# A change to a kernel

A Trainium2 kernel in raw Bass. Each change is traced through the code before it is run; then its result is given, and at the end why.

## The inputs

From the reference program:

~~~python
D_MODEL = 1024
BATCH = 1
SEQ = 512
DEPTH = 1
N_HEADS_A = 8
HEAD_DIM = 64
N_KV_GROUPS = 2
Q_PER_GROUP = N_HEADS_A // N_KV_GROUPS
D_ATTN = N_HEADS_A * HEAD_DIM
D_KV = N_KV_GROUPS * HEAD_DIM
CMP_BLOCK = 32
CMP_STRIDE = 16
CMP_HIDDEN = 256
SLC_BLOCK = 64
N_SELECT = 16
N_LOCAL = 2
WINDOW = 512
Q_CHUNK = 128
ATTN_SCALE = HEAD_DIM ** -0.5
NEG = -1e30
FORCE_SCORE = 1e4
D_RNN = D_MODEL
N_RNN_BLOCKS = 16
RNN_BLOCK = D_RNN // N_RNN_BLOCKS
CONV_WIDTH = 4
LRU_C = 8.0
D_FF = 4 * D_MODEL
EPS = 1e-6
IN_SIZES = (D_ATTN, D_KV, D_KV, D_KV, D_KV, D_KV, D_KV, N_HEADS_A * 3, D_RNN, D_RNN, D_MODEL, D_MODEL)
IN_SPLITS = tuple(int(v) for v in np.cumsum(IN_SIZES)[:-1])
D_IN = int(sum(IN_SIZES))
FOURIER_WIDTH = D_MODEL // 2
FOURIER_GROUPS = 4
FOURIER_GROUP_CH = FOURIER_WIDTH // FOURIER_GROUPS
SSM_WIDTH = D_MODEL // 2
SSM_GROUP_CH = 16
SSM_GROUPS = SSM_WIDTH // SSM_GROUP_CH
SSM_STATE = 64
DT_MIN = 1e-3
DT_MAX = 1e-1
N_BRANCHES = 2
MOE_GROUPS = 8
def setup_inputs(seed=0):
    out = dict(first_inputs(seed))
    for name, value in second_inputs(seed + 1).items():
        if name != "x":
            out[name + "_2"] = value
    return out
def setup_inputs(seed=0):
    import zlib
    import numpy as np
    out = dict(_drawn_inputs(seed))
    spreads = {}
    factors = {'norm1_w': 3.29,
     'cmp_pos_k': 8.0,
     'lru_b_a': 8.0,
     'lru_b_i': 8.0,
     'mix_norm_g_2': 3.502,
     'ssm_A_re_2': 8.0,
     'ffn_norm_g_2': 3.037,
     'router_group_b_2': 4.107,
     'router_expert_b_2': 6.521,
     'final_norm_g_2': 2.838}
    for name, (base, spread) in spreads.items():
        noise = np.random.default_rng([zlib.crc32(name.encode()), seed]).standard_normal(out[name].shape)
        drawn = base * np.exp(spread * noise) if base else spread * noise
        out[name] = __import__('jax').numpy.asarray(drawn.astype(out[name].dtype))
    for name, factor in factors.items():
        out[name] = (out[name] * factor).astype(out[name].dtype)
    return out
~~~

## The kernel

This version passes the check below. Parts that the changes do not touch are left out, as marked.

~~~python
import math
from contextlib import ExitStack
import numpy as np
import concourse.bass as bass
from concourse import mybir
F32 = mybir.dt.float32
I32 = mybir.dt.int32
U32 = mybir.dt.uint32
ACT = mybir.ActivationFunctionType
ALU = mybir.AluOpType
AX = mybir.AxisListType
P = 128
# ... lines 13 to 60 left out
        before = self.taken[b]
# ... lines 62 to 65 left out
    def ap(self, *name):
        b = self.at[name][0]
        return self.ps[:, 512 * b:512 * b + 512]
# ... lines 69 to 71 left out
    def free(self, *name):
        b, _, _, n = self.at[name]
        return self.s_free[b], n
# ... lines 75 to 85 left out
        self.before = {}
        self.ended = {}
        n = {}
        latest = {}
        for name, slot in plan:
# ... lines 91 to 103 left out
def program(nc, A, out):
    with ExitStack() as ctx:
# ... lines 106 to 108 left out
        def S(name):
            if name not in sems:
                sems[name] = ctx.enter_context(nc.semaphore(name))
            return sems[name]
        def dram(n, shape):
            return nc.dram_tensor(n, shape, F32).ap()
# ... lines 115 to 117 left out
        yo_d = dram("yo_d", (512, 512))
# ... lines 119 to 126 left out
        X = al(4, 1024)
# ... lines 128 to 132 left out
        H = al(8, 512)
# ... lines 134 to 181 left out
        halfb, sp, nab, z2, m4sp = small(16), small(8), small(8), small(8), small(8)
# ... lines 183 to 221 left out
        U = view(zone, 14336, 32, 64)
        Sp = view(zone, 16384, 2, 32, 64)
        Vf = view(WR[2], 0, 4, 4, 256)
        YS = view(zone, 4096, 32, 64)
        yT = view(zone, 0, 4, 512)
# ... lines 227 to 283 left out
        W = Slots(plan)
        tokens = ck("tok").rearrange("p (a b) -> p a b", a=2)
        EW = [A[n].rearrange("e (p t) n -> e p (t n)", p=P) for n in ("eg", "eu", "ed")]
        def loaded(*name):
            slot, n = W.at[name]
            return S(f"w{slot}"), n
        def slot(*name):
            return SLOT[W.at[name][0]]
        T = Psum(PS, [S(f"full{b}") for b in range(8)], [S(f"free{b}") for b in range(8)])
        def open_tile(pe, name, b, shares=1, table=T):
            b, before = table.new(name, b, shares)
            if before:
                pe.wait_ge(table.s_free[b], before)
            return PS[:, 512 * b:512 * b + 512]
        def tensor_program(pe):
            def chain(out, pieces, name, table=T):
                for k, (lhsT, rhs) in enumerate(pieces):
                    ins = pe.matmul(out, lhsT, rhs, start=k == 0, stop=k == len(pieces) - 1)
                ins.then_inc(table.f(*name), 1)
            def turned(n, i, src, banks):
                for h in range(2):
                    o = open_tile(pe, ("T", n, i, h), banks[h])
# ... lines 306 to 324 left out
            def dense(tile, name, m, b, shares=1):
                o = open_tile(pe, tile, b, shares)
                if m % 4 == 0:
                    pe.wait_ge(*loaded(name, m // 4))
# ... lines 329 to 347 left out
            pe.wait_ge(*loaded("winF", 0))
# ... lines 349 to 354 left out
            pe.wait_ge(*loaded("winN", 0))
# ... lines 356 to 360 left out
            def dense_steps(tile, name, m):
                o = open_tile(pe, tile, next_bank())
                pe.wait_ge(*loaded(name, m // 4))
# ... lines 364 to 394 left out
            def compress():
                for kv in range(2):
                    yield 1
                    w1 = view(slot("cw1", kv), 0, 16, 256)
                    pe.wait_ge(*loaded("cw1", kv))
# ... lines 400 to 495 left out
            def any_bank():
                ring[0] += 1
                return (ring[0] - 1) % 8
            pe.wait_ge(*loaded("mya", 0))
# ... lines 500 to 505 left out
            for m in range(8):
                w, at_ = slot("myr", m // 4), 1024 * (m % 4)
                o = open_tile(pe, ("yr", m), any_bank())
                pe.wait_ge(*loaded("myr", m // 4))
# ... lines 510 to 513 left out
            for i in range(4):
                for nh in range(2):
                    o = open_tile(pe, ("wo1", i, nh), nh)
                    if i == 0:
                        pe.wait_ge(*loaded("wo1", nh))
                    for k in range(8):
                        if i and nh == 0 and k == 4:
                            pe.wait_ge(*T.free("wo1", i - 1, 0))
                            pe.wait_ge(*T.free("wo1", i - 1, 1))
                            turned(1, i - 1, X, (2, 3))
                        ins = pe.matmul(o, MG1[:, k, 128 * i:128 * i + 128], wo[nh][:, k, :], start=k == 0, stop=k == 7)
                    ins.then_inc(T.f("wo1", i, nh), 1)
            for nh in range(2):
                W.ended[("wo1", nh)] = ("wo1", 3, nh)
            ring[0] = 4
            pe.wait_ge(*loaded("m1", 0))
            half_tile(1, ("m1", 0), "m1", 0, 0, any_bank())
            for nh in range(2):
                pe.wait_ge(*T.free("wo1", 3, nh))
            turned(1, 3, X, (2, 3))
            half_tile(1, ("m1", 1), "m1", 1, 0, any_bank())
            half_tile(1, ("m1", 0), "m1", 0, 1)
            half_tile(1, ("m1", 1), "m1", 1, 1)
            def mlp_in():
                yield 2
                for m in range(2, 32):
                    dense(("m1", m), "m1", m, any_bank())
                    yield 1
            def ssm():
                yield from pause(8)
                flat = BB.rearrange("p a b c -> p a (b c)")
                for c in range(8):
                    mb = MB2[c % 2]
                    o1 = open_tile(pe, ("mb", c, 0), any_bank())
                    o2_ = open_tile(pe, ("mb", c, 1), any_bank())
# ... lines 549 to 557 left out
                    for q in range(4):
                        gg = 4 * c + q
                        o = open_tile(pe, ("z", gg), any_bank())
                        cols = slice(16 * gg, 16 * gg + 16)
# ... lines 562 to 577 left out
            for s_ in range(7):
                pe.wait_ge(*loaded("m2", s_))
                w = view(slot("m2", s_), 0, 4, 1024)
# ... lines 581 to 589 left out
                W.ended[("m2", s_)] = s_
# ... lines 591 to 593 left out
            pe.wait_ge(*loaded("m2", 7))
            pe.wait_ge(S("ht"), 32)
            w = view(slot("m2", 7), 0, 4, 1024)
# ... lines 597 to 604 left out
            W.ended[("m2", 7)] = 7
            mix_norm(1)
            ring[0] = 0
            pe.wait_ge(*loaded("z2", 0))
            half_tile(2, ("z2", 0), "z2", 0, 0, any_bank())
            mix_norm(2)
            half_tile(2, ("z2", 1), "z2", 1, 0, any_bank())
            half_tile(2, ("z2", 2), "z2", 2, 0, any_bank())
            mix_norm(3)
            half_tile(2, ("z2", 3), "z2", 3, 0, any_bank())
            for m in range(4):
                half_tile(2, ("z2", m), "z2", m, 1)
            for m in range(4, 8):
                dense(("z2", m), "z2", m, any_bank())
            for ri, name in enumerate(("mbr", "mbi")):
                w = view(slot(name, 0), 0, 32, 128)
                pe.wait_ge(*loaded(name, 0))
                pe.wait_ge(S("u2"), 128)
                for g8 in range(4):
                    o = open_tile(pe, ("v", ri, g8), any_bank(), 2)
                    for q in range(8):
                        g = 8 * g8 + q
                        ins = pe.matmul(o[:, 64 * q:64 * q + 64], w[:, g, :], U[:, g, :], start=True, stop=True)
                    ins.then_inc(T.f("v", ri, g8), 1)
                W.ended[(name, 0)] = ("v", ri, 3)
            for m in range(4, 8):
                pe.wait_ge(*T.free("z2", m))
            for i in range(4):
                for gp in range(2):
                    o = open_tile(pe, ("vf", i, gp), any_bank())
                    for q in range(2):
                        ins = pe.matmul(o[:, 256 * q:256 * q + 256], ufT[:, 2 * gp + q, 128 * i:128 * i + 128], ck("cs"), start=True, stop=True)
                    ins.then_inc(T.f("vf", i, gp), 1)
# ... lines 638 to 687 stand in the diff
            for m in range(4):
# ... lines 689 to 700 stand in the diff
            pe.wait_ge(*loaded("wo2", 1))
            wo = [view(slot("wo2", nh), 0, 8, 512) for nh in range(2)]
            rw = RW.rearrange("p (a b) -> p a b", a=8)
            def project(i, nh, ks):
# ... lines 705 to 712 left out
            def turn(i, nh):
                pe.wait_ge(*T.free("wo2", i, nh))
                for part in ((0,), (1, 2))[nh]:
                    o = open_tile(pe, ("xr2", i, part), (2, 3, 7)[part])
                    for n, k in enumerate(TURNS[part]):
                        ins = pe.transpose(o[:, 128 * n:128 * n + 128], X[:, i, 128 * k:128 * k + 128], ident)
                    ins.then_inc(T.f("xr2", i, part), 1)
            def logits(i, nh):
# ... lines 721 to 723 left out
                for part in ((0,), (1, 2))[nh]:
                    pe.wait_ge(*T.free("xr2", i, part))
                for k in range(4 * nh, 4 * nh + 4):
                    ins = pe.matmul(T.ap("lg", i)[:, 0:72], H[:, k, 128 * i:128 * i + 128], rw[:, k, :], start=k == 0, stop=k == 7)
# ... lines 728 to 779 left out
            W.ended[("wo2", 0)] = ("wo2", 3, 0)
            W.ended[("wo2", 1)] = ("wo2", 3, 1)
# ... lines 782 to 796 left out
            for q in range(PAIRS):
                pe_pair(pe, T, q, lambda n: loaded("ex", 6 * q + n), lambda n: slot("ex", 6 * q + n), any_bank, ("gather", q % 2, 16 * ((q + 1) // 2)))
                if q == 0:
                    o = open_tile(pe, ("wtab",), any_bank())
# ... lines 801 to 804 left out
                for n in range(6):
                    W.ended[("ex", 6 * q + n)] = (("g", q), ("g", q), ("u", q), ("u", q), ("d", q, 1), ("d", q, 1))[n]
            pe_spread(pe, PAIRS - 1, any_bank)
# ... lines 808 to 814 left out
        def pe_spread(pe, q, bank):
# ... lines 816 to 818 left out
            for i in range(4):
                for nh in range(2):
                    o = open_tile(pe, ("sp", q, i, nh), bank())
                    pe.matmul(o, OH[q - WIDE][:, i, :], YE[:, 512 * nh:512 * nh + 512], start=True, stop=True).then_inc(T.f("sp", q, i, nh), 1)
        def pe_pair(pe, table, q, ready, weight, bank, gathered):
            x = XT
            if table is R_pair or q:
                g = XG[gathered[1]].rearrange("p (b a) -> p b a", b=8)
                pe.wait_ge(S(f"{gathered[0]}{gathered[1]}"), gathered[2])
                for hf in range(2):
                    o = open_tile(pe, ("xt", q, hf), bank(), 1, table)
# ... lines 830 to 832 left out
            for mat, name in enumerate(("g", "u")):
                o = open_tile(pe, (name, q), bank(), 1, table)
# ... lines 835 to 847 left out
            o = open_tile(pe, ("at", q), bank(), 1, table)
# ... lines 849 to 854 left out
            if q == PAIRS - 1:
                both = [open_tile(pe, ("d", q, nh), bank(), 1, table) for nh in range(2)]
# ... lines 857 to 868 left out
            for nh in range(2):
                o = open_tile(pe, ("d", q, nh), bank(), 1, table)
# ... lines 871 to 877 left out
        PTN = [(q, kb) for q, (i, jp, ty) in enumerate(QUADS) for kb in range(i + 1)]
        PTC = {t: c for c, t in enumerate(PTN)}
        def scalar_program(act):
            def square(src, scratch, total, sem):
                act.activation(scratch, src, ACT.Square, scale=1.0 / 32, accum_out=total).then_inc(S(sem), 1)
            def turn_out(n, i, gain):
                act.wait_ge(*T.full("T", n, i, 1))
                for k in range(4):
                    ins = act.activation(H[:, 4 + k, 128 * i:128 * i + 128], T.ap("T", n, i, 1)[:, 128 * k:128 * k + 128], ACT.Copy,
                                         scale=gain[:, 4 + k:5 + k])
                ins.then_inc(T.s("T", n, i, 1), 1)
            def copy(name, dst, src=None):
                act.wait_ge(*T.full(*name))
                act.activation(dst, T.ap(*name) if src is None else src, ACT.Copy).then_inc(T.s(*name), 1)
            act.dma_start(SMt, A["sm"]).then_inc(S("const"), 16)
            act.dma_start(CKt, A["ck"]).then_inc(S("const"), 16)
            act.wait_ge(S("x0"), 16)
            act.activation(norm_w[:, 0:1], X[:, 0, 0:1], ACT.Sqrt, scale=0.0)
            for i in range(4):
                act.wait_ge(S(f"x{i}"), 16)
                square(X[:, i, :], XN[:, i, :], norm_v[0][:, i:i + 1], "norm_sq")
                act.wait_ge(S("norm_var"), i + 1)
                act.activation(norm_s[0][:, i:i + 1], norm_v[0][:, i:i + 1], ACT.Sqrt).then_inc(S("norm_root"), 1)
                if i == 2:
                    act.wait_ge(S("const"), 32)
                if i > 1:
                    turn_out(0, i - 2, sm("n1"))
            turn_out(0, 2, sm("n1"))
            turn_out(0, 3, sm("n1"))
            for c in range(2):
                act.dma_start(y_d[512 * c:512 * c + 512, :], A["x"]).then_inc(S("y_init"), 16)
            act.wait_ge(S("lam"), 1)
            act.activation(lam_e, nab, ACT.Tanh, scale=1.0 / 16).then_inc(S("lam_tanh"), 1)
            for m in (0, 2):
                copy(("q", m), qT[:, m, :])
            copy(("k", 0), kT[:, 0, :])
            for m in range(4):
                copy(("kc", m), KC[m // 2][0:64, m % 2, :], T.ap("kc", m)[0:64, :])
# ... lines 916 to 924 left out
            def recurrent():
                for half in range(2):
                    for q in range(5):
                        if q < 4:
# ... lines 929 to 932 left out
                            copy(("xr", m), XR[m % 2][:, 3:515])
# ... lines 934 to 987 left out
            def cmp_scores():
                for i in range(4):
                    for h in range(2):
# ... lines 991 to 995 left out
                        if h == 0:
                            copy(("ct", i, 0), PCT[0:31, :, 128 * i:128 * i + 128],
                                 T.ap("ct", i, 0)[0:31, :].rearrange("p (a b) -> p a b", a=4))
            def attention():
# ... lines 1000 to 1011 left out
                for q, (i, jp, ty) in enumerate(QUADS):
# ... lines 1013 to 1017 left out
                    for kb in range(i + 1):
                        c = PTC[(q, kb)]
                        if c % 2 == 0:
                            if c > 1:
                                act.wait_ge(S("pv"), c - 1)
                            copy(("pt", c), PTR[0])
                        yield 1
                        if more and kb == 0:
                            scores(2 * q + 3)
                        yield 1
            def attention_branch():
                yield from compress()
                yield from cmp_scores()
                yield from attention()
            weave(attention_branch(), recurrent())
            act.wait_ge(S("rnn"), 8)
            act.dma_start(X, A["x"].rearrange("(i p) d -> p i d", p=P)).then_inc(S("x0"), 16)
            used = view(zone, 4096, 4, 1024)
            for i in range(4):
                for nh in range(2):
                    act.wait_ge(*T.free("wo1", i, nh))
                square(X[:, i, :], used[:, i, :], norm_v[1][:, i:i + 1], "norm_sq")
                if i:
                    turn_out(1, i - 1, sm("n2"))
            turn_out(1, 3, sm("n2"))
# ... lines 1043 to 1049 left out
            def ssm():
                act.wait_ge(*T.full("wo1", 3, 1))
                act.dma_start(BB.rearrange("p a b c -> p (a b c)"), A["bb"]).then_inc(S("bc"), 16)
                act.dma_start(CC.rearrange("p a b c -> p (a b c)"), A["cc"]).then_inc(S("bc"), 16)
# ... lines 1054 to 1061 left out
                for c in range(8):
                    td, mb, gs, st = TD2[c % 2], MB2[c % 2], slice(4 * c, 4 * c + 4), S(f"st{c % 2}")
# ... lines 1064 to 1069 left out
                    for n in range(2):
                        copy(("mb", c, n), td[:, n, :])
                    act.wait_ge(*T.free("mb", c, 0))
                    act.dma_start(mbr_d[:, gs, :], four(td[:, 0, :])).then_inc(st, 16)
                    act.wait_ge(*T.free("mb", c, 1))
                    act.dma_start(mbi_d[:, gs, :], four(td[:, 1, :])).then_inc(st, 16)
                    act.wait_ge(S("mcm"), c + 1)
                    act.dma_start(mcr_d[:, gs, :], four(mb[:, 0, :])).then_inc(st, 16)
                    act.dma_start(mci_d[:, gs, :], four(mb[:, 1, :])).then_inc(st, 16)
# ... lines 1079 to 1081 left out
                    for q in range(4):
                        gg = 4 * c + q
                        copy(("z", gg), Zt[0:16, 272 * q:272 * q + 272], T.ap("z", gg)[0:16, 0:272])
# ... lines 1085 to 1088 left out
                    act.dma_start(z_d[:, gs, :], Zt[0:16, :].rearrange("p (a b) -> p a b", a=4)).then_inc(st, 16)
                    yield
            weave(mlp_in(), ssm())
            def row_load(name):
                act.dma_start(row, A[name].partition_broadcast(P)).then_inc(S("row"), 16)
# ... lines 1094 to 1097 left out
            def sums(i):
                for nh in range(2):
                    act.wait_ge(*T.free("m2", i, nh))
                    square(X[:, i, 512 * nh:512 * nh + 512], XN[:, i, 512 * nh:512 * nh + 512], half_v[:, 2 * i + nh:2 * i + nh + 1], "half_sq")
# ... lines 1102 to 1104 left out
            def sum_b(i):
                act.wait_ge(S("xb"), i + 1)
                square(X[:, i, :], XN[:, i, :], norm_v[2][:, i:i + 1], "norm_sq")
# ... lines 1108 to 1131 left out
            act.dma_start(RW, A["rw"]).then_inc(S("rw"), 16)
            act.dma_start(RB, A["rb"].partition_broadcast(P)).then_inc(S("rw"), 16)
# ... lines 1134 to 1139 left out
            act.dma_start(u_d.rearrange("(m p) t -> p m t", p=P), usT).then_inc(S("u"), 16)
            act.wait_ge(S("u"), 16)
            uv = u_d.rearrange("(g c) (j k) -> j c g k", c=16, j=8)
            for j in range(8):
                act.dma_start(U[16 * j:16 * j + 16, :, :], uv[j]).then_inc(S("u2"), 16)
            for m in (4, 6):
                copy(("z2", m), ufT[:, m - 4, :])
            for ri in range(2):
                for g8 in range(4):
                    copy(("v", ri, g8), Vp[0:64, ri, 8 * g8:8 * g8 + 8, :],
                         T.ap("v", ri, g8).rearrange("p (a b) -> p a b", a=8)[0:64])
            act.wait_ge(S("m2w"), 7)
            for i in range(4):
                for gp in range(2):
                    copy(("vf", i, gp), Vf[:, i, 2 * gp:2 * gp + 2, :], T.ap("vf", i, gp).rearrange("p (a b) -> p a b", a=2))
# ... lines 1155 to 1169 stand in the diff
                act.wait_ge(S("y_poly"), m + 1)
                act.activation(TM2[m], TM2[m], ACT.Tanh, scale=GELU).then_inc(S("y_tanh"), 1)
            for m in range(4):
                act.wait_ge(*T.full("glu", m))
                act.activation(TM2[m], T.ap("glu", m), ACT.Tanh, scale=0.5).then_inc(T.s("glu", m), 1)
            for m in range(8):
                for n in range(2):
                    act.wait_ge(*T.full("mg2", m, n))
                    if m > 1:
                        act.wait_ge(S("mg2"), m - 1)
                    else:
                        act.wait_ge(S("yglu"), 4)
                    act.activation(TM2[2 * (m % 2) + n], T.ap("mg2", m, n), ACT.Tanh, scale=0.5).then_inc(T.s("mg2", m, n), 1)
            act.activation(norm_w[:, 4:5], ident[:, 0:1], ACT.Sqrt)
            for i in range(4):
                def half_square(nh):
                    act.wait_ge(*T.free("wo2", i, nh))
                    act.activation(squared[nh], X[:, i, 512 * nh:512 * nh + 512], ACT.Square, scale=1.0 / 32,
                                   accum_out=half_v[:, 2 * i + nh:2 * i + nh + 1]).then_inc(S("half_sq"), 1)
                half_square(0)
                copy(("xr2", i, 0), H[:, 0:4, 128 * i:128 * i + 128], T.ap("xr2", i, 0).rearrange("p (a b) -> p a b", a=4))
                half_square(1)
                copy(("xr2", i, 2), H[:, 6:8, 128 * i:128 * i + 128], T.ap("xr2", i, 2)[:, 0:256].rearrange("p (a b) -> p a b", a=2))
# ... lines 1193 to 1195 left out
                act.activation(Z[:, i, :].rearrange("p (b a) -> p b a", b=8), X[:, i, :].rearrange("p (a b) -> p b a", b=8),
# ... lines 1197 to 1220 left out
        def act_end(act):
            act.activation(s5, s5, ACT.Sqrt, scale=0.0)
            for i in range(4):
                act.wait_ge(S("xadd"), 2 * i + 2)
                act.activation(Z[:, i, :], X[:, i, :], ACT.Square, accum_out=v5[:, i:i + 1]).then_inc(S("l_sq"), 1)
            act.wait_ge(S("l_var"), 1)
            act.activation(s5, v5, ACT.Sqrt).then_inc(S("l_root"), 1)
        def vector_program(dve):
# ... lines 1229 to 1241 left out
            def turn_out(n, i, gain):
                dve.wait_ge(*T.full("T", n, i, 0))
                dve.tensor_tensor(H[:, 0:4, 128 * i:128 * i + 128], T.ap("T", n, i, 0).rearrange("p (a b) -> p a b", a=4),
                                  bc(gain[:, 0:4], 2, 128), ALU.mult).then_inc(T.s("T", n, i, 0), 1)
            def copy(name, dst, src=None):
                dve.wait_ge(*T.full(*name))
                dve.tensor_copy(dst, T.ap(*name) if src is None else src).then_inc(T.s(*name), 1)
            for i in range(4):
# ... lines 1250 to 1255 left out
                dve.tensor_scalar(XN[:, i, :], X[:, i, :], r, None, ALU.mult).then_inc(S("xn"), 1)
# ... lines 1257 to 1349 left out
            def compress():
                for kv in range(2):
# ... lines 1352 to 1371 left out
                    if kv == 0:
                        copy(("cmp", 0), kcT, T.ap("cmp", 0)[:, 0:31])
# ... lines 1374 to 1378 left out
            def cmp_scores():
                for i in range(4):
                    for h in range(2):
# ... lines 1382 to 1389 left out
                        after(own(dve.tensor_reduce(st, s3, op=ALU.max, axis=AX.X)))
# ... lines 1391 to 1393 left out
                        after(own(dve.tensor_reduce(st, s3, op=ALU.add, axis=AX.X)))
# ... lines 1395 to 1402 left out
                        if h == 1:
                            copy(("ct", i, 1), PCT[32:63, :, 128 * i:128 * i + 128],
                                 T.ap("ct", i, 1)[0:31, :].rearrange("p (a b) -> p a b", a=4))
            def attention():
                def scores(u):
# ... lines 1408 to 1416 left out
                    after(own(dve.tensor_reduce(mx, both[:, :, 0:nk], op=ALU.max, axis=AX.X)))
# ... lines 1418 to 1432 left out
                for q, (i, jp, ty) in enumerate(QUADS):
# ... lines 1434 to 1437 left out
                    for kb in range(i + 1):
                        c = PTC[(q, kb)]
                        if c % 2 == 1:
                            if c > 1:
                                dve.wait_ge(S("pv"), c - 1)
                            copy(("pt", c), PTR[1])
# ... lines 1444 to 1448 left out
                    if q % 4 == 3:
                        copy(("o", i), attnT[:, :, 128 * i:128 * i + 128], T.ap("o", i).rearrange("p (a b) -> p a b", a=4))
# ... lines 1451 to 1453 left out
                yield from attention()
            weave(attention_branch(), recurrent())
            for n, name in enumerate(("ya", "yr")):
                for m in range(8):
                    g = GT[n][:, m, :]
                    dve.wait_ge(*T.free("gate", 2 * m + n))
                    dve.wait_ge(*T.full(name, m))
                    dve.scalar_tensor_tensor(g, g, 1.0, T.ap(name, m), ALU.add, ALU.mult).then_inc(T.s(name, m), 1)
            dve.wait_ge(S("x0"), 32)
            for i in range(4):
                for nh in range(2):
                    xs = X[:, i, 512 * nh:512 * nh + 512]
                    dve.wait_ge(*T.full("wo1", i, nh))
                    dve.scalar_tensor_tensor(xs, T.ap("wo1", i, nh), 0.5, xs, ALU.mult, ALU.add).then_inc(T.s("wo1", i, nh), 1)
                if i:
                    turn_out(1, i - 1, sm("n2"))
# ... lines 1470 to 1514 left out
            lo, hi = slice(0, 64), slice(64, 128)
# ... lines 1516 to 1552 left out
            for ri in range(2):
                own(dve.tensor_copy(BZ[0:64, ri, :], flat[0:64, ri, :]))
                after(own(dve.tensor_copy(BZ[64:128, 2 + ri, :], flat[64:128, ri, :])))
# ... lines 1556 to 1560 left out
            def outer(pw, mat, c, mr, mi):
                gs = slice(4 * c, 4 * c + 4)
                p0 = bc(pw[:, 0, gs, :], 3, 16)
                m0, m1 = bc(mat[:, 0, gs, :], 2, 8), bc(mat[:, 1, gs, :], 2, 8)
# ... lines 1565 to 1608 left out
            def add_m2(i):
                for nh in range(2):
                    xs = X[:, i, 512 * nh:512 * nh + 512]
                    dve.wait_ge(*T.full("m2", i, nh))
                    dve.scalar_tensor_tensor(xs, T.ap("m2", i, nh), norm_r[1][:, i:i + 1], xs, ALU.mult, ALU.add).then_inc(T.s("m2", i, nh), 1)
            def final_norm(i):
# ... lines 1615 to 1621 left out
                dve.scalar_tensor_tensor(X[:, i, :], X[:, i, :], r, row, ALU.mult, ALU.mult).then_inc(S("xb"), 1)
            def mix_norm(i):
# ... lines 1624 to 1630 left out
                dve.tensor_scalar(XN[:, i, :], X[:, i, :], r, None, ALU.mult).then_inc(S("xn"), 1)
# ... lines 1632 to 1651 left out
            for m in (5, 7):
                copy(("z2", m), ufT[:, m - 4, :])
            after(own(dve.tensor_copy(RHO, bc(RHO8, 2, 64))))
            after(own(dve.memset(RHO[:, :, 0], 0.0)))
            for ri in range(2):
                for g8 in range(4):
                    copy(("v", ri, g8), Vp[64:128, ri, 8 * g8:8 * g8 + 8, :],
                         T.ap("v", ri, g8).rearrange("p (a b) -> p a b", a=8)[64:128, :, ::-1])
            for ri in range(2):
                for g8 in range(4):
                    dve.wait_ge(*T.free("v", ri, g8))
# ... lines 1663 to 1665 left out
            gr_, gi_ = Sp[:, 0], Sp[:, 1]
# ... lines 1667 to 1679 left out
            f_, b_ = slice(0, 64), slice(64, 128)
            dve.wait_ge(S("sp_zero"), 2)
            dve.tensor_tensor(gr_[f_, :, 1:64], vr[f_, :, 0:63], vi[f_, :, 0:63], ALU.subtract).then_inc(S("sp"), 1)
            dve.tensor_tensor(gr_[b_, :, 62::-1], vr[b_, :, 0:63], vi[b_, :, 0:63], ALU.subtract).then_inc(S("sp"), 1)
# ... lines 1684 to 1686 left out
            dve.tensor_tensor(gi_[f_, :, 1:64], vr[f_, :, 0:63], vi[f_, :, 0:63], ALU.add).then_inc(S("sp"), 1)
            dve.tensor_tensor(gi_[b_, :, 62::-1], vr[b_, :, 0:63], vi[b_, :, 0:63], ALU.add).then_inc(S("sp"), 1)
            dve.wait_ge(S("sp"), 4)
            for g8 in (1, 3):
                copy(("ys", g8), YS[:, 8 * g8:8 * g8 + 8, :], T.ap("ys", g8).rearrange("p (a b) -> p a b", a=8))
# ... lines 1692 to 1700 stand in the diff
                dve.tensor_tensor(b1, b1, y, ALU.mult).then_inc(S("y_poly"), 1)
                dve.wait_ge(S("y_tanh"), m + 1)
                after(ts(b1, b1, 1.0, 0.5, ALU.add, ALU.mult))
                dve.tensor_tensor(y, b1, y, ALU.mult).then_inc(S("ygelu"), 1)
            for m in range(4):
# ... lines 1706 to 1708 left out
                dve.tensor_tensor(yG[:, m, :].rearrange("p (k j) -> p j k", j=8), b1.rearrange("p (j k) -> p j k", j=8),
                                  yT[:, m, :].rearrange("p (j k) -> p j k", j=8), ALU.mult).then_inc(S("yglu"), 1)
            for m in range(8):
                for n in range(2):
                    x = TM2[2 * (m % 2) + n]
                    dve.wait_ge(*T.free("mg2", m, n))
                    dve.wait_ge(*T.full("mg2", m, 2 + n))
                    dve.scalar_tensor_tensor(x, x, 1.0, T.ap("mg2", m, 2 + n), ALU.add, ALU.mult).then_inc(T.s("mg2", m, 2 + n), 1)
                for n in range(2):
                    dve.wait_ge(*T.free("mg2", m, 2 + n))
                dve.tensor_tensor(MG2[:, m, :], TM2[2 * (m % 2)], TM2[2 * (m % 2) + 1], ALU.add).then_inc(S("mg2"), 1)
# ... lines 1720 to 1725 left out
            def add_rows(i, nh):
                xs = X[:, i, 512 * nh:512 * nh + 512]
# ... lines 1728 to 1742 left out
            def half_turn(i):
                dve.wait_ge(*T.full("xr2", i, 1))
                dve.tensor_copy(H[:, 4:6, 128 * i:128 * i + 128],
                                T.ap("xr2", i, 1)[:, 0:256].rearrange("p (a b) -> p a b", a=2)).then_inc(T.s("xr2", i, 1), 1)
            def choose(i):
# ... lines 1748 to 1756 left out
                after(own(dve.tensor_reduce(es[:, i, :], le.rearrange("p g e -> p e g"), op=ALU.add, axis=AX.X)))
# ... lines 1758 to 1769 left out
            def place(i):
                dve.wait_ge(*T.full("rank", i))
                after(tt(rt, E[:, :, i, :], bc(T.ap("rank", i)[:, 0:64], 1, 2), ALU.mult))
                dve.tensor_reduce(RK[:, :, i], rt, op=ALU.add, axis=AX.X).then_inc(T.s("rank", i), 1)
# ... lines 1774 to 1793 left out
            def weights():
# ... lines 1795 to 1798 left out
                dve.tensor_reduce(cnt, T.ap("cnt")[:, 0:64], op=ALU.max, axis=AX.X).then_inc(T.s("cnt"), 1)
# ... lines 1800 to 1807 left out
                after(own(dve.tensor_reduce(pg, e8, op=ALU.add, axis=AX.X)))
# ... lines 1809 to 1839 left out
        def dve_comb(dve, n, done, buf, landed, count=16):
# ... lines 1841 to 1844 left out
            dve.scalar_tensor_tensor(X[:, i, :], buf, WA[:, c, i:i + 1], X[:, i, :], ALU.mult, ALU.add).then_inc(done, 1)
# ... lines 1846 to 1850 left out
                dve.tensor_tensor(xs, xs, T.ap("sp", q, i, nh), ALU.add).then_inc(S("xadd"), 1)
# ... lines 1852 to 1912 left out
        def dve_end(dve):
            dve_last(dve, Count(S("last")))
            dve.wait_ge(S("row2"), 16)
            for i in range(4):
                dve.scalar_tensor_tensor(Z[:, i, :], X[:, i, :], r5[:, i:i + 1], row2, ALU.mult, ALU.mult).then_inc(S("fin_row"), 1)
# ... lines 1918 to 1930 left out
        def gpsimd_program(pool):
# ... lines 1932 to 1948 left out
            def ssm():
                turn = [0]
                def outer(pw, mat, c):
                    gs = slice(4 * c, 4 * c + 4)
                    p1 = bc(pw[:, 1, gs, :], 3, 16)
                    for n in (1, 0):
# ... lines 1955 to 1957 left out
                        pool.tensor_tensor(T2.rearrange("p (a b c) -> p a b c", a=4, b=8), p1, bc(mat[:, n, gs, :], 2, 8),
# ... lines 1959 to 1978 left out
            pool.memset(Sp[0:64, :, :, 0], 0.0).then_inc(S("sp_zero"), 1)
            pool.memset(Sp[64:128, :, :, 63], 0.0).then_inc(S("sp_zero"), 1)
            pool.wait_ge(S("mg2"), 8)
# ... lines 1982 to 2029 left out
        def sync_program(sp):
            def load(name, src, n=4096):
                s, v = loaded(*name)
                before = W.before[name]
                if before is not None:
                    end = W.ended[before]
# ... lines 2036 to 2039 left out
                    else:
                        sp.wait_ge(*T.full("m2", 3, 1))
                sp.dma_start(slot(*name)[:, 0:n], src).then_inc(s, 16)
            def fours(name, g, total):
                n = 1024 * min(4, total - 4 * g)
                load((name, g), A[name][:, 4096 * g:4096 * g + n], n)
            def block(i):
                sp.dma_start(X[:, i, :], A["x"][128 * i:128 * i + 128, :]).then_inc(S(f"x{i}"), 16)
            block(0)
            block(1)
            sp.dma_start(slot("winF", 0)[:, 0:2048], A["winF"][:, 0:2048]).then_inc(S("wfirst"), 16)
            block(2)
            block(3)
            sp.dma_start(slot("winF", 0)[:, 2048:4096], A["winF"][:, 2048:4096]).then_inc(loaded("winF", 0)[0], 16)
            for g in range(1, 3):
                fours("winF", g, 26)
            load(("winN", 0), A["winN"], 8 * 280)
            for kv in range(2):
                load(("cw1", kv), A["cw1"][:, kv, :])
            sp.wait_ge(S("xn"), 4)
            sp.dma_start(LRU, A["lru"]).then_inc(S("lru"), 16)
# ... lines 2061 to 2063 left out
            load(("mya", 0), A["mya"])
            for g in range(2):
                load(("myr", g), A["myr"][:, 4096 * g:4096 * g + 4096])
            for nh in range(2):
                load(("wo1", nh), A["wo1"][:, 4096 * nh:4096 * nh + 4096])
# ... lines 2069 to 2072 left out
            for g in range(8):
                load(("m2", g), A["m2"][:, 4096 * g:4096 * g + 4096])
# ... lines 2075 to 2079 left out
            load(("dft", 0), A["dft"])
            load(("mbr", 0), mbr_d.rearrange("p a b -> p (a b)"))
            load(("mbi", 0), mbi_d.rearrange("p a b -> p (a b)"))
            sp.wait_ge(*T.full(*W.ended[W.before[("z", 0)]]))
            for ji in range(8):
                sp.dma_start(slot("z", 0)[16 * ji:16 * ji + 16, :].rearrange("p (a b) -> p a b", a=32),
                             z_d[:, :, 16 * (8 - ji):16 * (8 - ji) + 128]).then_inc(loaded("z", 0)[0], 16)
            for hf in range(2):
                sp.wait_ge(*T.full(*W.ended[W.before[("mc", hf)]]))
                for n, src in enumerate((mcr_d, mci_d)):
                    sp.dma_start(slot("mc", hf)[:, 2048 * n:2048 * n + 2048],
                                 src[:, 16 * hf:16 * hf + 16, :].rearrange("p a b -> p (a b)")).then_inc(loaded("mc", hf)[0], 16)
# ... lines 2092 to 2101 stand in the diff
            for n in range(6 * PAIRS):
                q, k = n // 6, n % 6
                if n == 0:
                    sp.wait_ge(S("sp"), 4)
                if n == 3:
                    sp.wait_ge(*T.full("mg2", 7, 2))
# ... lines 2108 to 2116 left out
            for e in range(2):
                sp.wait_ge(*T.full(*W.ended[W.before[("ex", 6 * PAIRS - 4 + e)]]))
            for k in range(4):
                for e in range(2):
                    sp.dma_start(slot("ex", 6 * PAIRS - 4 + e)[:, 1024 * k:1024 * k + 1024],
                                 EW[1][2 * PAIRS - 2 + e][:, 1024 * k:1024 * k + 1024]).then_inc(S(f"up{k}"), 16)
            for e in range(2):
                sp.wait_ge(*T.full(*W.ended[W.before[("ex", 6 * PAIRS - 2 + e)]]))
            for k in range(4):
                for e in range(2):
                    sp.dma_start(slot("ex", 6 * PAIRS - 2 + e)[:, 1024 * k:1024 * k + 1024],
                                 EW[2][2 * PAIRS - 2 + e][:, 1024 * k:1024 * k + 1024]).then_inc(S(f"last{k}"), 16)
            sp.wait_ge(*T.full("g", PAIRS - 1))
            sp.dma_start(row2, A["fn2"].partition_broadcast(P)).then_inc(S("row2"), 16)
# ... lines 2131 to 2143 left out
        def pe_round(pe, q):
            banks = [0]
            def bank():
                banks[0] += 1
                return banks[0] - 1
            pe_pair(pe, R_pair, 0, lambda n: (S(f"w{n}"), 16), lambda n: SLOT[n], bank, ("rgather", 0, 16))
# ... lines 2150 to 2202 left out
        with nc.Block() as block:
# ... lines 2204 to 2208 left out
            def _(act):
                scalar_program(act)
                more_rounds(act, "A", act_more, act_round)
# ... lines 2212 to 2328 left out
_INS = ["x", "sm", "ck", "rw", "rb", "winF", "winN", "lru", "cw1", "mgg", "mya", "myr", "wo1", "m1", "m2", "fn1", "bb", "cc", "z2", "dft", "glu",
        "mg2", "wo2", "fn2", "eg", "eu", "ed"]
def kernel(**inputs):
# ... lines 2332 to 2335 left out
    A = {n: nc.dram_tensor("in_" + n, arrays[n].shape, F32, kind="ExternalInput").ap() for n in _INS}
# ... lines 2337 to 2340 left out
~~~

## The check

Each version is built for the chip and then run in the instruction-level simulator with its race detector on. The run must end, and the outputs must be finite and agree with the reference within bounds. A version can fail by a data race, a semaphore race, a deadlock, NaN or inf, wrong values, a read of memory that it has not written, or a refusal by the build. The simulator fills memory that was never written with NaN and refuses most reads of bytes that still belong to an earlier tile. The race detector takes semaphore waits and drains, with what follows from them, as order. Queue order serves between TensorE's matmuls and transposes, except in the row-tile case below; on another engine it does not order a compute instruction's write after an earlier compute instruction's read, whatever the distance. It also counts as data races, when nothing orders them, two engines on one PSUM bank and 32-partition quadrant, reads included; two matmuls from different row tiles of one tiling mode into one bank and quadrant; and two Pool instructions in which different Q7 cores both read or both write the same 16 partitions, the cores being counted from each operand's start partition. A wait on an engine's compute instruction covers its earlier compute instructions. Most reads of SBUF or PSUM bytes last written under another tensor's name are refused, padding included.

## Change 1, to the kernel above

~~~diff
--- before.py
+++ after.py
@@ -638,50 +638,62 @@
             for i in range(4):
                 for gp in range(2):
                     pe.wait_ge(*T.free("vf", i, gp))
+            def within(g8):
+                open_tile(pe, ("ys", g8), 4 + g8)
+                for q in range(8):
+                    g = 8 * g8 + q
+                    pe.matmul(T.ap("ys", g8)[:, 64 * q:64 * q + 64], slot("z", 0)[:, 128 * g:128 * g + 128], U[:, g, :],
+                              start=q == 0, stop=False)
             pe.wait_ge(*loaded("dft", 0))
             cf = view(slot("dft", 0), 0, 2, 4, 512)
             for g in range(4):
-                o = open_tile(pe, ("yf", g), any_bank())
+                if g == 1:
+                    pe.wait_ge(*loaded("z", 0))
+                if g == 3:
+                    within(2)
+                if g:
+                    within(g if g == 3 else g - 1)
+                o = open_tile(pe, ("yf", g), g)
                 chain(o, [(Vf[:, k % 4, g, 128 * (k // 4):128 * (k // 4) + 128], cf[:, k // 4, k % 4, :]) for k in range(8)], ("yf", g))
-            W.ended[("dft", 0)] = ("yf", 3)
-            pe.wait_ge(S("sp"), 4)
-            for g8 in range(4):
-                o = open_tile(pe, ("ys", g8), any_bank())
-                if g8 == 0:
-                    pe.wait_ge(*loaded("z", 0))
+            W.ended[("dft", 0)] = W.ended[("z", 0)] = ("yf", 3)
+            def borders(g8):
                 if g8 % 2 == 0:
                     pe.wait_ge(*loaded("mc", g8 // 2))
                 for q in range(8):
                     g = 8 * g8 + q
-                    wz, wm = slot("z", 0), slot("mc", g // 16)
-                    d = 128 * (g % 16)
-                    for k, (lhsT, rhs) in enumerate(((wz[:, 128 * g:128 * g + 128], U[:, g, :]), (wm[:, d:d + 128], Sp[:, 0, g, :]),
-                                                     (wm[:, 2048 + d:2048 + d + 128], Sp[:, 1, g, :]))):
-                        ins = pe.matmul(o[:, 64 * q:64 * q + 64], lhsT, rhs, start=k == 0, stop=k == 2)
+                    wm, d = slot("mc", g // 16), 128 * (g % 16)
+                    for ri in range(2):
+                        ins = pe.matmul(T.ap("ys", g8)[:, 64 * q:64 * q + 64], wm[:, 2048 * ri + d:2048 * ri + d + 128], Sp[:, ri, g, :],
+                                        start=False, stop=q == 7 and ri == 1)
                 ins.then_inc(T.f("ys", g8), 1)
-            W.ended[("z", 0)] = W.ended[("mc", 1)] = ("ys", 3)
-            W.ended[("mc", 0)] = ("ys", 1)
-            for g in range(4):
-                pe.wait_ge(*T.free("yf", g))
-            def gate_tiles(m, bank):
+            def gate_tile(m, n, b):
                 pe.wait_ge(*loaded("mg2", m))
+                w, at_ = slot("mg2", m), 1024 * n
+                o = open_tile(pe, ("mg2", m, n), b)
+                chain(o, [(w[:, at_ + 128 * k:at_ + 128 * k + 128], H[:, k, :]) for k in range(8)], ("mg2", m, n))
+            def fourier_tile(m, b):
                 w = slot("mg2", m)
-                for n, at_ in enumerate((0, 1024)):
-                    o = open_tile(pe, ("mg2", m, n), bank())
-                    chain(o, [(w[:, at_ + 128 * k:at_ + 128 * k + 128], H[:, k, :]) for k in range(8)], ("mg2", m, n))
-                o = open_tile(pe, ("mg2", m, 2), bank())
+                o = open_tile(pe, ("mg2", m, 2), b)
                 chain(o, [(w[:, 2048 + 128 * k:2176 + 128 * k], yfT[:, k, :]) for k in range(4)], ("mg2", m, 2))
             def state_tile(m, b):
                 w = slot("mg2", m)
                 o = open_tile(pe, ("mg2", m, 3), b)
                 chain(o, [(w[:, 2560 + 128 * k:2688 + 128 * k], yG[:, k, :]) for k in range(4)], ("mg2", m, 3))
                 W.ended[("mg2", m)] = ("mg2", m, 3)
-            early = [0]
-            def early_bank():
-                early[0] += 1
-                return early[0] - 1
-            gate_tiles(0, early_bank)
-            gate_tiles(1, early_bank)
+            pe.wait_ge(S("sp"), 4)
+            borders(0)
+            borders(1)
+            W.ended[("mc", 0)] = ("ys", 1)
+            for g in range(4):
+                pe.wait_ge(*T.free("yf", g))
+            gate_tile(0, 0, 0)
+            borders(2)
+            gate_tile(0, 1, 1)
+            borders(3)
+            W.ended[("mc", 1)] = ("ys", 3)
+            fourier_tile(0, 2)
+            gate_tile(1, 0, 3)
+            gate_tile(1, 1, 4)
             pe.wait_ge(S("ygelu"), 4)
             pe.wait_ge(*loaded("glu", 0))
             wg_ = view(slot("glu", 0), 0, 4, 4, 128)
@@ -689,12 +701,15 @@
                 o = open_tile(pe, ("glu", m), 6 + m % 2)
                 chain(o, [(wg_[:, m, k, :], yT[:, k, :]) for k in range(4)], ("glu", m))
             W.ended[("glu", 0)] = ("glu", 3)
+            fourier_tile(1, 5)
             pe.wait_ge(S("yglu"), 4)
             state_tile(0, 6)
             state_tile(1, 7)
             ring[0] = 0
             for m in range(2, 8):
-                gate_tiles(m, any_bank)
+                gate_tile(m, 0, any_bank())
+                gate_tile(m, 1, any_bank())
+                fourier_tile(m, any_bank())
                 state_tile(m, any_bank())
             pe.wait_ge(S("mg2"), 8)
             pe.wait_ge(*loaded("wo2", 0))
@@ -1155,15 +1170,14 @@
             for g in range(4):
                 copy(("yf", g), yfT[:, g, :])
             act.wait_ge(S("sp"), 4)
-            for g8 in (0, 2):
-                copy(("ys", g8), YS[:, 8 * g8:8 * g8 + 8, :], T.ap("ys", g8).rearrange("p (a b) -> p a b", a=8))
+            yv = yo_d.rearrange("(g c) (j k) -> j c g k", c=16, j=8)
             for g8 in range(4):
+                gs = slice(8 * g8, 8 * g8 + 8)
+                if g8 % 2 == 0:
+                    copy(("ys", g8), YS[:, gs, :], T.ap("ys", g8).rearrange("p (a b) -> p a b", a=8))
                 act.wait_ge(*T.free("ys", g8))
-            yv = yo_d.rearrange("(g c) (j k) -> j c g k", c=16, j=8)
-            for j in range(8):
-                act.dma_start(yv[j], YS[16 * j:16 * j + 16, :, :]).then_inc(S("y1"), 16)
-            act.wait_ge(S("y1"), 128)
-            act.dma_start(yT, yo_d.rearrange("(m p) t -> p m t", p=P)).then_inc(S("y2"), 16)
+                for j in range(8):
+                    act.dma_start(yv[j][:, gs, :], YS[16 * j:16 * j + 16, gs, :]).then_inc(S("y1"), 16)
             for m in range(4):
                 act.wait_ge(S("yskip"), m + 1)
                 act.activation(TM2[m], yT[:, m, :], ACT.Square).then_inc(S("y_sq"), 1)
@@ -1692,9 +1706,9 @@
             dve.wait_ge(S("rw"), 32)
             rw3 = RW.rearrange("p (a b) -> p a b", a=8)
             dve.tensor_tensor(rw3, rw3, bc(ck("gf"), 2, 72), ALU.mult).then_inc(S("rwg"), 1)
-            dve.wait_ge(S("y2"), 16)
             for m in range(4):
                 y, b1 = yT[:, m, :], TM2[m]
+                dve.wait_ge(S("y2"), 16 * m + 16)
                 dve.scalar_tensor_tensor(y, usT[:, m, :], sm("dsk")[:, m:m + 1], y, ALU.mult, ALU.add).then_inc(S("yskip"), 1)
                 dve.wait_ge(S("y_sq"), m + 1)
                 after(ts(b1, b1, 0.044715, 1.0, ALU.mult, ALU.add))
@@ -2092,10 +2106,20 @@
             def mixing(m):
                 load(("mg2", m), A["mg2"][:, 3072 * m:3072 * m + 3072], 3072)
             sp.wait_ge(*T.full("yf", 3))
+            def turned_y(m):
+                sp.wait_ge(S("y1"), 128 * (m + 1))
+                if m:
+                    sp.wait_ge(S("y2"), 16 * m)
+                sp.dma_start(yT[:, m, :], yo_d[128 * m:128 * m + 128, :]).then_inc(S("y2"), 16)
             mixing(0)
             mixing(1)
+            turned_y(0)
             load(("glu", 0), A["glu"], 2048)
-            for m in range(2, 8):
+            turned_y(1)
+            turned_y(2)
+            mixing(2)
+            turned_y(3)
+            for m in range(3, 8):
                 mixing(m)
             for nh in range(2):
                 load(("wo2", nh), A["wo2"][:, 4096 * nh:4096 * nh + 4096])
~~~

### Trace

1. Inventory, in diff order.
 - PE: `within(g8)` is new. It opens `("ys", g8)` in bank 4+g8 and issues eight matmuls with z and `U`. The `yf` tiles are pinned to banks 0..3. `W.ended[("z", 0)]` becomes `("yf", 3)`.
 - PE: `borders(g8)` adds the `mc` × `Sp` products with `start=False`. `gate_tiles` is split into `gate_tile` and `fourier_tile`, on banks 0, 1, 2, 3, 4, then 5.
 - PE: the loop for m=2..7 is respelled with the same tiles.
 - Scalar: the ys copy, the wait on free and eight stores to `yo_d` are now done per g8, all on `y1`. The wait on 128 and the single `yT` load are gone.
 - Vector: the wait `y2` 16 becomes `16 * m + 16` per m.
 - Sync: `turned_y(m)` waits on `y1` and `y2` and loads `yT[:, m, :]`. It is placed among the `mg2` and `glu` loads.

2. Does the split accumulation survive in the bank? `start=q == 0` is true for columns 0:64 only. The Trainium skill's PSUM page says the first flag clears the written bits over the whole 2 KiB bank and the quadrants written. So q=0 clears and writes 0:64, and q=1..7 find clear bits and overwrite 64:128 up to 448:512. In `borders` each q finds set bits and adds the two products. That gives three terms per column, as before. The last flag sits at q=7, ri=1, where `then_inc` also sits.

3. Does another tile enter banks 4..7 between `within` and `borders`? The trips run yf0 in bank 0; within(0) in 4, yf1 in 1; within(1) in 5, yf2 in 2; within(2) in 6, within(3) in 7, yf3 in 3. Then borders(0) and borders(1), gate (0,0) in bank 0, borders(2), gate (0,1) in bank 1, borders(3). No tile lands on a pending bank. Gate (1,0) goes to bank 3, and gate (1,1) to bank 4, where `open_tile` waits for ys0's copy. Fourier 1 takes bank 5 after ys1, and glu takes 6 and 7 after ys2 and ys3. The waits `pe.wait_ge(table.s_free[b], before)` close this. Each ys tile raises its full semaphore once, so the counts hold.

4. Are the operands present? `within` reads z after `loaded("z", 0)` at g=1, and `U` after the earlier `S("u2"), 128`. `borders` reads `Sp` after `S("sp"), 4`, and `mc` at g8=0 and g8=2. `fourier_tile(0, 2)` reads `yfT` after the four waits on free yf. `fourier_tile` carries no load wait, but `gate_tile(m, 0, ...)` waited for that m earlier on the same engine.

5. Can z's slot be reused too early? Its reads end with within(3), which is issued before yf3's chain. Matmuls complete in program order by the TensorE page, so `("yf", 3)` covers them.

6. Could the earlier demands make a slot cycle? PE now needs z before yf1, and mg2 0 before borders(2). The z load waits for the end of its slot's predecessor, and the slot plan is left out. A cycle would need z behind dft, or mg2 0 behind mc 1. No printed line shows either one. Likewise mixing(2) stands before turned_y(3), and would hang if its slot waited for glu, mg2 0 or mg2 1. This stays undecided and carries no verdict.

7. What do the stores address? `yv = yo_d.rearrange("(g c) (j k) -> j c g k", c=16, j=8)` sliced with gs = 8·g8..8·g8+8 touches rows 16·8·g8 onward, 128 rows per g8. turned_y(m) reads `yo_d[128 * m:128 * m + 128, :]`, exactly the rows of g8=m. The shapes are 16×8×64 on both sides. The mapping is right, so only the ordering remains.

8. When may turned_y(0) read? Its guard is `sp.wait_ge(S("y1"), 128 * (m + 1))`, which is 128 for m=0. Group g8=0 issues eight DMAs of 16, giving 128. Is anything of group 1 held back until those arrive? On Scalar, g8=1 skips the copy, waits `T.free("ys", 1)` and issues eight more stores on the same `y1`. That free comes from Vector's copy of ys 1, which needs only `sp` and PE's borders(1). Neither depends on `y1` or `y2`. The removed line `act.wait_ge(S("y1"), 128)` had let the one group land in full.

9. So up to 256 of increments can be outstanding at the wait for 128, and more once groups 2 and 3 are issued. For example, 112 of group 0's increments plus 16 early ones from single engines already in group 1 give 128 while rows 0..127 still lack data. Could one queue order them? The DMA page says completion is not FIFO per issuing engine. It also warns that two DMAs in flight on one semaphore let a later one's completions fill the count. The queue does not close it.

10. The other trips: m=1 waits 256 and m=2 waits 384, each open to the next group's increments. m=3 waits 512, the total, and is sound. Different increments can therefore meet the first three waits. The same gap leaves the reads of `yo_d` unordered against the stores.

11. Is `y2` sound? turned_y(1) first waits `y2` 16, turned_y(2) waits 32 and turned_y(3) waits 48. Only one load is in flight, and Vector's waits at 16, 32, 48 and 64 are exact. The suspicion does not carry over to `y2`.

12. Do the stores read settled YS? Even g8 is copied on Scalar and odd g8 on Vector. In both cases `act.wait_ge(*T.free("ys", g8))` precedes the store. `YS` is at zone 4096 and `yT` at 0..2048, so a `yT` load does not overlap a pending YS store.

13. Weighing: the accumulation, banks, operands and `y2` hold. The slot plan is unseen. The `y1` waits at 128, 256 and 384 can be met by increments of later groups, on a path where nothing delays those groups. The ambiguous wait is met before the read it was to protect, so the semaphore race ranks above the DRAM data race it causes. The forecast is a failure reported as a semaphore race on `y1`.

Verdict before the run: it fails with a semaphore race (chance of passing: 7 in 100).

### Result

The version failed with a semaphore race.

~~~text
SemaphoreRace: SP (I-11382) waits for semaphore $205 y1 >= 128, which can be met by Activation (I-7087) (incremented it to 16), Activation (I-7088) (incremented it to 32), Activation (I-7089) (incremented it to 48), Activation (I-7090) (incremented it to 64), Activation (I-7091) (incremented it to 80), Activation (I-7092) (incremented it to 96), Activation (I-7093) (incremented it to 112), Activation (I-7094) (incremented it to 128) and also by Activation (I-7096) (incremented it to 144), Activation (I-7097) (incremented it to 160), Activation (I-7098) (incremented it to 176), Activation (I-7099) (incremented it to 192), Activation (I-7100) (incremented it to 208), Activation (I-7101) (incremented it to 224), Activation (I-7102) (incremented it to 240), Activation (I-7103) (incremented it to 256): on hardware the wait may pass after either.
~~~

## Trying a fix

Step 9 found this fault: SP (I-11382) waits for y1 >= 128, which group 0's I-7087 to I-7094 and group 1's I-7096 to I-7103 can meet. Each group's stores must start only after earlier groups land; a wait on Scalar also closes 256 and 384, without new semaphores.

~~~diff
--- before.py
+++ after.py
@@ -1177,4 +1177,6 @@
                     copy(("ys", g8), YS[:, gs, :], T.ap("ys", g8).rearrange("p (a b) -> p a b", a=8))
                 act.wait_ge(*T.free("ys", g8))
+                if g8:
+                    act.wait_ge(S("y1"), 128 * g8)
                 for j in range(8):
                     act.dma_start(yv[j][:, gs, :], YS[16 * j:16 * j + 16, gs, :]).then_inc(S("y1"), 16)
~~~

Scalar now waits for 128, 256 and 384 before groups 1, 2 and 3, so their increments follow those that each earlier wait counts; 512 is the total. The stores depend on no later load, so the waits add no cycle. The copy of each group stays ahead of its wait. The remaining risk is a hidden fault in the unseen slot plan, such as `mixing(2)` before `turned_y(3)`, or an earlier user of the bytes of `yT`. Chance of passing: 84 in 100.

The patched version passed the check.

The pass confirms that ordering the groups on Scalar closes the race; it does not test the waits at 256 and 384 separately, and the patched version was not run on a chip. "Must start only after earlier groups land" is too strong: one semaphore per group would do. The patch cures the fault with more order than needed, giving up overlap between groups' stores and holding the ys 2 copy behind group 0's stores. The slot-plan risk was a guess at left-out lines.

## Why change 1 failed

The rule is that a wait for a count names particular DMAs only if no other increment can fill that count. It comes from the message and from the Trainium skill's DMA page. A further increment is safe when it is ordered after the wait, or after the increments that the wait counted.

In the earlier kernel eight stores made up all of `y1`, and one wait for their full total stood before the single load of `yT`.

By the DMA page a chip could be harmed too: `yT[:, m, :]` could be loaded from `yo_d` rows whose stores have not landed. That was not run on a chip.

The trace in hindsight. The forecast was right. Step 9 decided it, and step 8 had shown that group 1 depends on neither `y1` nor `y2`.

Step 10's further waits at 256 and 384 follow by the same arithmetic but are not named in the message. The DRAM race of steps 10 and 13 was not reported; in the patched version each load of `yT` follows all the stores of its group. Step 6 left the slot plan open; the patched version keeps that load order and ran without a deadlock, so no such cycle showed. The same pass agrees with the split accumulation of steps 2 and 3.

To carry over. When one batch of DMAs is split into groups that are awaited one by one, check for each intermediate threshold whether a later group's DMAs can already be in flight on the same semaphore; issue order on one queue does not make the partial count mean the first group.
